# A change to a kernel

A Trainium2 kernel in Tile for eight cores. Each change is traced through the code before it is run; then its result is given, and at the end why.

## The inputs

From the reference program:

~~~python
D_MODEL = 2048
BATCH = 1
SEQ = 256
DEPTH = 1
RET_HEADS = 8
RET_DK = 128
RET_DV = 256
RET_CHUNK = 128
ROPE_BASE = 10000.0
SWA_Q_HEADS = 16
SWA_KV_HEADS = 4
SWA_HEAD_DIM = 64
SWA_WINDOW = 128
SWA_BLOCK = 128
D_FF = 5632
CONV_WIDTH = 3
RMS_EPS = 1e-6
RET_QK_W = RET_HEADS * RET_DK
RET_V_W = RET_HEADS * RET_DV
SWA_Q_W = SWA_Q_HEADS * SWA_HEAD_DIM
SWA_KV_W = SWA_KV_HEADS * SWA_HEAD_DIM
IN_WIDTHS = (RET_QK_W, RET_QK_W, RET_V_W, RET_V_W, SWA_Q_W, SWA_KV_W, SWA_KV_W, D_MODEL, D_MODEL)
IN_WIDTH = sum(IN_WIDTHS)
IN_SPLITS = tuple(int(s) for s in np.cumsum(IN_WIDTHS)[:-1])
kernel_name = "hybrid_retention_swa_sink_convffn"
_drawn_inputs = setup_float32
def setup_float32(seed: int = 0) -> dict:
    key = jax.random.key(0)
    ks = jax.random.split(key, 16)
    f = jnp.float32
    L = DEPTH
    def nrm(k, shape, scale):
        return jax.random.normal(k, shape, f) * scale
    return {
        "x": jax.random.normal(ks[0], (BATCH, SEQ, D_MODEL), f),
        "g_pre_mix": 1.0 + nrm(ks[1], (L, D_MODEL), 0.02),
        "w_in": nrm(ks[2], (L, D_MODEL, IN_WIDTH), D_MODEL ** -0.5),
        "w_ret_o": nrm(ks[3], (L, RET_V_W, D_MODEL), RET_V_W ** -0.5),
        "w_swa_o": nrm(ks[4], (L, SWA_Q_W, D_MODEL), SWA_Q_W ** -0.5),
        "w_out": nrm(ks[5], (L, D_MODEL, D_MODEL), D_MODEL ** -0.5),
        "swa_sinks": nrm(ks[6], (L, SWA_Q_HEADS), 0.5),
        "g_post_mix": 1.0 + nrm(ks[7], (L, D_MODEL), 0.02),
        "g_pre_ffn": 1.0 + nrm(ks[8], (L, D_MODEL), 0.02),
        "w_up": nrm(ks[9], (L, D_MODEL, 2 * D_FF), D_MODEL ** -0.5),
        "conv_w": nrm(ks[10], (L, CONV_WIDTH, 2 * D_FF), CONV_WIDTH ** -0.5),
        "conv_b": nrm(ks[11], (L, 2 * D_FF), 0.01),
        "w_down": nrm(ks[12], (L, D_FF, D_MODEL), D_FF ** -0.5),
        "g_post_ffn": 1.0 + nrm(ks[13], (L, D_MODEL), 0.02),
    }
def setup_float32(seed=0):
    import zlib
    import numpy as np
    out = dict(_drawn_inputs(seed))
    spreads = {}
    factors = {'swa_sinks': 5.094,
     'g_post_mix': 3.433,
     'g_pre_ffn': 3.452,
     'conv_b': 6.883,
     'g_post_ffn': 4.806}
    for name, (base, spread) in spreads.items():
        noise = np.random.default_rng([zlib.crc32(name.encode()), seed]).standard_normal(out[name].shape)
        drawn = base * np.exp(spread * noise) if base else spread * noise
        out[name] = __import__('jax').numpy.asarray(drawn.astype(out[name].dtype))
    for name, factor in factors.items():
        out[name] = (out[name] * factor).astype(out[name].dtype)
    return out
def setup_inputs():
    return {k: jnp.asarray(v).astype(jnp.bfloat16) for k, v in setup_float32(0).items()}
~~~

## The kernel

This version passes the check below.

~~~python
import ml_dtypes
import numpy as np
import concourse.bass as bass
from concourse import mybir
BF = mybir.dt.bfloat16
F32 = mybir.dt.float32
ACT = mybir.ActivationFunctionType
OP = mybir.AluOpType
AX = mybir.AxisListType
RG = [list(range(8))]
EPS = 1e-6
KT = 16
WAXES = ("core_a", "core_b", "hbm")
def input_shard_spec():
    return {
        "w_ret_o": (None, None, WAXES),
        "w_swa_o": (None, None, WAXES),
        "w_out": (None, WAXES, None),
        "w_down": (None, WAXES, None),
    }
def _tables():
    d = 128
    inv = 1.0 / (10000.0 ** (np.arange(0, d, 2, dtype=np.float64) / d))
    ang = np.arange(256, dtype=np.float64)[:, None] * inv[None, :]
    cos, sin = np.cos(ang).T, np.sin(ang).T
    trig = np.zeros((128, 2, 256), np.float32)
    trig[:64, 0], trig[64:, 0] = cos, cos
    trig[:64, 1], trig[64:, 1] = sin, -sin
    gam = 1.0 - 2.0 ** (-5.0 - np.arange(8, dtype=np.float64))
    k = np.arange(128)[:, None]
    q = np.arange(256)[None, :]
    rel = q - k
    dec = np.where(rel[None] >= 0, gam[:, None, None] ** np.maximum(rel, 0)[None], 0.0) * (128.0 ** -0.5)
    qi = np.arange(128)[:, None]
    kj = np.arange(128)[None, :]
    msk = np.zeros((128, 2, 128), np.float32)
    msk[:, 0] = np.where(kj > qi, 0.0, -1e30)
    msk[:, 1] = np.where(kj <= qi, 0.0, -1e30)
    ident = np.eye(128, dtype=np.float32)
    p = np.arange(128)
    blk = (p[:, None] // 8 == p[None, :] // 8).astype(np.float32) / 2048.0
    return trig.reshape(128, 512), dec.astype(np.float32), msk.reshape(128, 256), ident, blk
def kernel(tc, ins, outs):
    with (
        tc.sbuf_pool(name="wp", bufs=1) as wp,
        tc.sbuf_pool(name="sb", bufs=1) as sb,
        tc.sbuf_pool(name="tp", bufs=3) as tp,
        tc.psum_pool(name="ps", bufs=4) as pm,
        tc.psum_pool(name="pb", bufs=4) as pb,
    ):
        with tc.manual_schedule():
            _body(tc, ins, outs, wp, sb, tp, pm, pb)
def _body(tc, ins, outs, wp, sb, tp, pm, pb):
    nc = tc.nc
    x = ins["x"][0]
    w_in, w_up = ins["w_in"][0], ins["w_up"][0]
    w_ret_o, w_swa_o, w_out, w_down = (ins[n][0] for n in ("w_ret_o", "w_swa_o", "w_out", "w_down"))
    out = outs[0][0]
    V, S, T, G = nc.vector, nc.scalar, nc.tensor, nc.gpsimd
    trig_n, dec_n, msk_n, ident_n, blk_n = _tables()
    d_trig = nc.inline_tensor(trig_n, name="c_trig")
    d_dec = nc.inline_tensor(dec_n, name="c_dec")
    d_cst = nc.inline_tensor(np.concatenate([ident_n, blk_n], axis=1).astype(ml_dtypes.bfloat16), name="c_cst")
    d_msk = nc.inline_tensor(msk_n.astype(ml_dtypes.bfloat16), name="c_msk")
    def mm_ps(shape, dtype=F32):
        return pm.tile(shape, dtype, name="mm", tag="mm")
    def sbt(name, shape, dtype=BF, tag=None):
        return sb.tile(shape, dtype, name=name, tag=tag or name)
    def f256(name, shape=(128, 256)):
        return tp.tile(list(shape), F32, name=name, tag="f256", bufs=10)
    def b256(name):
        return tp.tile([128, 256], BF, name=name, tag="b256", bufs=5)
    xs = [sbt(f"x{h}", [128, 2048], tag=f"row{h}") for h in range(2)]
    cst = sbt("cst", [128, 256])
    grow = sbt("grow", [16, 128])
    msk = sbt("msk", [128, 256])
    trig = sbt("trig", [128, 2, 256], F32)
    idb = cst[:, 0:128]
    nc.sync.dma_start(out=xs[0][:], in_=x[0:128, :])
    nc.sync.dma_start(out=xs[1][:], in_=x[128:256, :])
    nc.scalar.dma_start(out=cst[:], in_=d_cst[:, :])
    nc.scalar.dma_start(out=grow[:], in_=ins["g_pre_mix"][0].rearrange("(k p) -> k p", p=128))
    nc.scalar.dma_start(out=trig[:], in_=d_trig[:, :].rearrange("p (t n) -> p t n", t=2))
    nc.scalar.dma_start(out=msk[:], in_=d_msk[:, :])
    ones = sbt("ones", [128, 128], F32)
    nhalf = sbt("nhalf", [128, 1], F32)
    sq0, sq1 = sbt("sq0", [128, 256]), sbt("sq1", [128, 256])
    V.memset(ones[:], 1.0)
    V.memset(nhalf[:], -0.5)
    V.memset(sq0[:], 0.0)
    V.memset(sq1[:], 0.0)
    e1 = [sbt(f"e1_{h}", [128, 8, 384]) for h in range(2)]
    r1 = [sbt(f"r1_{h}", [128, 8, 256]) for h in range(2)]
    h2 = [sbt(f"h2_{h}", [128, 8, 256]) for h in range(2)]
    r2 = [t[:, :, 0:256] for t in e1]
    yo = r1
    pidg = nc.gpsimd.partition_id()
    dec = sbt("dec", [128, 256], F32)
    snk = sbt("snk", [128, 2])
    pid = nc.sync.partition_id()
    chain = []
    def ld(out, in_, depth=2, after=()):
        d = nc.sync.dma_start(out=out, in_=in_)
        deps = [chain[-depth]] if depth and len(chain) >= depth else []
        for a in (*deps, *after):
            tc.add_manual_dep(d.ins, a.ins.name,
                              mybir.DependencyInfo(mybir.DependencyClass.Sync, mybir.DependencyReason.DATA),
                              reason="load order")
        chain.append(d)
        return d
    def cols(base, width, idx=None, k0=0, k1=KT):
        idx = pid if idx is None else idx
        return w_in[k0 * 128:k1 * 128, bass.ds(idx * width + base, width)].rearrange("(k p) c -> p k c", p=128)
    wa0 = wp.tile([128, KT, 512], BF, name="wa0", tag="wa0")
    wa1 = wp.tile([128, KT, 512], BF, name="wa1", tag="wa1")
    wa2 = wp.tile([128, KT, 512], BF, name="wa2", tag="wa2")
    wa3 = wp.tile([128, KT, 256], BF, name="wa3", tag="wa3")
    w_ro = wp.tile([128, 16, 256], BF, name="w_ro")
    w_so = wp.tile([128, 8, 256], BF, name="w_so")
    w_o = wp.tile([128, 2, 2048], BF, name="w_o")
    kvh = pid // 2
    w_k, w_q, w_sk, w_sq = (wa0[:, :, o:o + 128] for o in (0, 128, 256, 384))
    w_vs, w_g, w_gr, w_gs = wa1[:, :, 0:320], wa2[:, :, 0:256], wa2[:, :, 256:512], wa3[:]
    ld(w_k, cols(1024, 128), 0)
    ld(w_q, cols(0, 128), 0)
    ld(wa0[:, :, 256:320], cols(7168, 64, kvh), 0)
    ld(w_sq, cols(6144, 128))
    for k0 in (0, 8):
        ld(wa1[:, k0:k0 + 8, 0:256], cols(2048, 256, None, k0, k0 + 8))
    ld(wa1[:, :, 256:320], cols(7424, 64, kvh))
    for base, w in ((4096, w_g), (7680, w_gr), (9728, w_gs)):
        for k0 in (0, 8):
            ld(w[:, k0:k0 + 8, :], cols(base, 256, None, k0, k0 + 8))
    sd = nc.sync.dma_start
    crow = sbt("crow", [44, 128])
    consts = []
    def bcast_rows(name):
        t = sbt(name, [128, 256])
        g = ins[name][0].rearrange("(g c) -> g c", c=256)
        consts.append(lambda: sd(out=t[:], in_=g.partition_broadcast(16)))
        return t
    gpost, gpre, gpost2 = (bcast_rows(n) for n in ("g_post_mix", "g_pre_ffn", "g_post_ffn"))
    xr = [sbt(f"xr{h}", [128, 256]) for h in range(2)]
    for h in range(2):
        consts.append(lambda h=h: sd(out=xr[h][:], in_=x[bass.ds(pid * 16 + h * 128, 16), :].rearrange(
            "a (g c) -> a g c", g=8)))
    for src, nj, o in ((ins["conv_w"][0], 3, 0), (ins["conv_b"], 1, 33)):
        for s in range(2):
            r0 = o + s * 5 * nj
            consts.append(lambda src=src, nj=nj, s=s, r0=r0: sd(
                out=crow[r0:r0 + 5 * nj, :],
                in_=src[:, bass.ds(pid * 704 + 5632 * s, 640)].rearrange("j (b p) -> j b p", p=128)))
            r1_ = o + 10 * nj
            consts.append(lambda src=src, nj=nj, s=s, r0=r1_: sd(
                out=crow[r0:r0 + nj, s * 64:s * 64 + 64], in_=src[:, bass.ds(pid * 704 + 5632 * s + 640, 64)]))
    def some_consts(n):
        for _ in range(min(n, len(consts))):
            consts.pop(0)()
    for k0 in (0, 8):
        ld(w_ro[:, k0:k0 + 8, :], w_ret_o[k0 * 128:(k0 + 8) * 128, :].rearrange("(k p) c -> p k c", p=128))
        some_consts(2)
    ld(w_so[:], w_swa_o.rearrange("(k p) c -> p k c", p=128))
    some_consts(2)
    for kb in range(2):
        ld(w_o[:, kb, :], w_out[kb * 128:(kb + 1) * 128, :])
        some_consts(2)
    w_u = [None] * 3
    for i in range(3):
        c0 = (0, 256, 448)[i]
        t = wp.tile([128, KT, 512], BF, name=f"w_u{i}", tag=f"wa{(0, 2, 1)[i]}")
        for k0 in (0, 8):
            for s in range(2):
                ld(t[:, k0:k0 + 8, s * 256:s * 256 + 256],
                   w_up[k0 * 128:(k0 + 8) * 128, bass.ds(pid * 704 + (5632 * s + c0), 256)].rearrange(
                       "(k p) c -> p k c", p=128))
                some_consts(2)
        w_u[i] = t
    w_d = []
    for i in range(3):
        t = wp.tile([128, 2, 2048], BF, name=f"w_d{i}", tag="wa3" if i == 2 else f"w_d{i}")
        for j in range(2):
            kp = 64 if i == 2 and j == 1 else 128
            r0 = (2 * i + j) * 128
            ld(t[0:kp, j, :], w_down[r0:r0 + kp, :])
        w_d.append(t)
    hT = sbt("hT", [128, KT, 256])
    rbc = sbt("rbc", [128, 256], F32)
    trg = sbt("trg", [128, 2, 256], F32)
    gcol = sbt("gcol", [128, 16], F32)
    idf, blk = sbt("idf", [128, 128], F32), sbt("blk", [128, 128], F32)
    epsc = sbt("epsc", [128, 1], F32)
    rstd, rstdh, ssx = (sbt(n, [128, 2], F32) for n in ("rstd", "rstdh", "ssx"))
    snkf = sbt("snkf", [128, 2], F32)
    snd = [sbt(f"snd{h}", [128, 384]) for h in range(2)]
    s0, s1 = sbt("s0", [128, 256]), sbt("s1", [128, 128])
    vv = [sbt(f"vv{h}", [128, 256]) for h in range(2)]
    sv = [sbt(f"sv{h}", [128, 2, 64]) for h in range(2)]
    skT = sbt("skT", [128, 256])
    thg = [sbt(f"thg{n}", [128, 2, 2, 128], F32) for n in range(2)]
    def exch(cc, i, dst, src, **kw):
        inc = cc.remote_dma_broadcast_einops(dst, src, remote_sem=cc.sems[i], **kw)
        cc.wait_inc(cc.sems[i], inc, acquire=[dst])
    def allgather(cc, i, dst, src):
        exch(cc, i, dst[:], src[:], repeat="R p f -> S p R f")
    def scatter(cc, i, dst, src):
        exch(cc, i, dst[:], src[:].rearrange("p (g c) -> p g c", g=8), rearrange="R (S a) g c -> S (a g) R c")
    fillers = []
    def fill(n):
        while n > 0 and fillers:
            try:
                n -= next(fillers[0])
            except StopIteration:
                fillers.pop(0)
    def drain(g):
        for _ in g:
            pass
        if g in fillers:
            fillers.remove(g)
    def proj(w, lo, wd):
        p = mm_ps([128, wd])
        for k in range(KT):
            T.matmul(p[:], w[:, k, :], hT[:, k, lo:lo + wd], start=(k == 0), stop=(k == KT - 1))
        return p
    def gates(n, s):
        w = (w_gr, w_gs)[s]
        p = pb.tile([128, 2, 128], F32, name="gp", tag="big")
        for b in range(2):
            for k in range(KT):
                T.matmul(p[:, b, :], w[:, k, b * 128:(b + 1) * 128], hT[:, k, n * 128:(n + 1) * 128],
                         start=(k == 0), stop=(k == KT - 1))
                yield 1
        gt = f256("gt", (128, 2, 128))
        V.tensor_tensor(gt[:], p[:], rbc[:, n * 128:(n + 1) * 128].unsqueeze(1).to_broadcast([128, 2, 128]), OP.mult)
        S.activation(thg[n][:, s], gt[:], ACT.Tanh, scale=0.5)
        yield 0
    def rope_a(p):
        a, b = f256("rope_a"), f256("rope_b")
        V.tensor_tensor(a[:], p[:], trg[:, 0, :], OP.mult)
        V.tensor_tensor(b[0:64, :], p[64:128, :], trg[64:128, 1, :], OP.mult)
        V.tensor_tensor(b[64:128, :], p[0:64, :], trg[0:64, 1, :], OP.mult)
        return a, b
    def rope(p, name):
        a, b = rope_a(p)
        q = sbt(name, [128, 256])
        V.tensor_tensor(q[:], a[:], b[:], OP.add)
        return q
    sw = {}
    def swa_scores(n):
        nk = 128 * (n + 1)
        p = mm_ps([128, 2, 256])
        for j, sq in enumerate((sq0, sq1)):
            T.matmul(p[:, j, 0:nk], sq[:, n * 128:(n + 1) * 128], skT[:, 0:nk], start=True, stop=True)
        mk = msk[:, 256 - nk:256].unsqueeze(1).to_broadcast([128, 2, nk])
        sc = tp.tile([128, 2, 256], F32, name="sc", tag="sm", bufs=4)
        V.scalar_tensor_tensor(sc[:, :, 0:nk], p[:, :, 0:nk], 0.125, mk, OP.mult, OP.add)
        sw[n] = dict(nk=nk, sc=sc)
    def swa_max(n):
        s = sw[n]
        nk, sc = s["nk"], s["sc"]
        m, d, nm = (tp.tile([128, 2], F32, name=i) for i in ("m", "d", "nm"))
        V.tensor_reduce(m[:], sc[:, :, 0:nk], AX.X, OP.max)
        V.tensor_tensor(m[:], m[:], snkf[:], OP.max)
        V.tensor_scalar(nm[:], m[:], -1.0, None, OP.mult)
        V.tensor_tensor(d[:], snkf[:], m[:], OP.subtract)
        e = tp.tile([128, 2, 256], F32, name="e", tag="sm", bufs=4)
        sm, es = (tp.tile([128, 2], F32, name=i) for i in ("smx", "es"))
        for j in range(2):
            S.activation(e[:, j, 0:nk], sc[:, j, 0:nk], ACT.Exp, bias=nm[:, j:j + 1], accum_out=sm[:, j:j + 1])
        S.activation(es[:], d[:], ACT.Exp)
        s.update(e=e, sm=sm, es=es)
    def swa_norm(n):
        s = sw[n]
        nk, e, sm, es = s["nk"], s["e"], s["sm"], s["es"]
        V.tensor_tensor(sm[:], sm[:], es[:], OP.add)
        V.reciprocal(sm[:], sm[:])
        pp = tp.tile([128, 2, 256], BF, name="pp", tag="smb", bufs=4)
        for j in range(2):
            V.tensor_scalar(pp[:, j, 0:nk], e[:, j, 0:nk], sm[:, j:j + 1], None, OP.mult)
        s["pp"] = pp
    def swa_trans(n):
        pp = sw[n]["pp"]
        pt = mm_ps([128, 2, 2, 128], BF)
        for j in range(2):
            for c in range(n + 1):
                T.transpose(pt[:, j, c, :], pp[:, j, c * 128:(c + 1) * 128], idb)
        pT = tp.tile([128, 2, 2, 128], BF, name="pT", tag="smb", bufs=4)
        S.copy(pT[:, :, 0:n + 1, :], pt[:, :, 0:n + 1, :])
        sw[n]["pT"] = pT
    def swa_out(n):
        pT = sw[n]["pT"]
        po = mm_ps([128, 2, 128])
        for j in range(2):
            for c in range(n + 1):
                T.matmul(po[:, j, :], sv[c][:].rearrange("p a c -> p (a c)"), pT[:, j, c, :],
                         start=(c == 0), stop=(c == n))
        S.copy(snd[n][0:64, 256:384], po[0:64, 0, :])
        S.copy(snd[n][64:128, 256:384], po[64:128, 1, :])
    rt_ = {}
    def ret_gate(n):
        p = mm_ps([128, 256])
        for k in range(KT):
            T.matmul(p[:], hT[:, k, n * 128:(n + 1) * 128], w_g[:, k, :], start=(k == 0), stop=(k == KT - 1))
        th, g2 = f256("th"), f256("g2")
        S.activation(th[:], p[:], ACT.Tanh, scale=rstdh[:, n:n + 1])
        V.scalar_tensor_tensor(g2[:], th[:], 1.0, p[:], OP.add, OP.mult)
        rt_[n] = dict(g2=g2)
    def ret_out(n):
        po = mm_ps([128, 256])
        if n == 0:
            T.matmul(po[:], s0[:, 0:128], vv[0][:], start=True, stop=True)
        else:
            T.matmul(po[:], s0[:, 128:256], vv[0][:], start=True, stop=False)
            T.matmul(po[:], s1[:], vv[1][:], start=False, stop=True)
        ss = tp.tile([128, 1], F32, name="ss")
        jk = b256("jk")
        S.activation(jk[:], po[:], ACT.Square, accum_out=ss[:])
        V.tensor_scalar(ss[:], ss[:], 1.0 / 256, EPS, OP.mult, OP.add)
        G.tensor_tensor(ss[:], ss[:], nhalf[:], OP.pow)
        rt_[n].update(po=po, ss=ss)
    def ret_scale(n):
        r = rt_[n]
        ss = r["ss"]
        V.tensor_tensor(ss[:], ss[:], rstdh[:, n:n + 1], OP.mult)
        rt = b256("rt")
        V.scalar_tensor_tensor(rt[:], r["po"][:], ss[:], r["g2"][:], OP.mult, OP.mult)
        r["rt"] = rt
    def ret_trans(n):
        rt = rt_[n]["rt"]
        pt = mm_ps([128, 2, 128], BF)
        for c in range(2):
            T.transpose(pt[:, c, :], rt[:, c * 128:(c + 1) * 128], idb)
        V.tensor_copy(snd[n][:, 0:256], pt[:].rearrange("p a c -> p (a c)"))
    mxs = {}
    def mix_in(n):
        pr = mm_ps([128, 2, 128])
        for b in range(2):
            for k in range(16):
                T.matmul(pr[:, b, :], w_ro[:, k, b * 128:(b + 1) * 128],
                         e1[n][:, k // 2, (k % 2) * 128:(k % 2 + 1) * 128], start=(k == 0), stop=(k == 15))
        m1 = f256("m1", (128, 2, 128))
        V.scalar_tensor_tensor(m1[:], thg[n][:, 0], 1.0, pr[:], OP.add, OP.mult)
        psw = mm_ps([128, 2, 128])
        for b in range(2):
            for k in range(8):
                T.matmul(psw[:, b, :], w_so[:, k, b * 128:(b + 1) * 128],
                         e1[n][:, k, 256:384], start=(k == 0), stop=(k == 7))
        m2 = f256("m2", (128, 2, 128))
        V.scalar_tensor_tensor(m2[:], thg[n][:, 1], 1.0, psw[:], OP.add, OP.mult)
        mx = tp.tile([128, 2, 128], BF, name="mx", tag="b256", bufs=5)
        V.tensor_tensor(mx[:], m1[:], m2[:], OP.add)
        mxs[n] = mx
    def evict4(part, nb, pw, scale=None):
        o = part[:, nb * 512:(nb + 1) * 512]
        if nb % 2 == 0:
            if scale is None:
                S.copy(o, pw[:])
            else:
                S.activation(o, pw[:], ACT.Copy, scale=scale)
        elif scale is None:
            V.tensor_copy(o, pw[:])
        else:
            V.tensor_scalar(o, pw[:], scale, None, OP.mult)
    def mix_out(cc, n):
        mx = mxs[n]
        part = sbt(f"part{n}", [128, 2048], tag=f"row{n}")
        for nb in range(4):
            pw = pb.tile([128, 512], F32, name="big", tag="big")
            for kb in range(2):
                T.matmul(pw[:], mx[:, kb, :], w_o[:, kb, nb * 512:(nb + 1) * 512], start=(kb == 0), stop=(kb == 1))
            evict4(part, nb, pw, 0.5)
        scatter(cc, 2 + n, r1[n], part)
    def rowsum(src):
        py = mm_ps([128, 256])
        for r in range(8):
            T.matmul(py[:], idb, src[:, r, :], start=(r == 0), stop=(r == 7))
        return py
    def rowstat(src):
        jk = b256("jk2")
        ss = tp.tile([128, 1], F32, name="ss2")
        rs = tp.tile([128, 1], F32, name="rs2")
        S.activation(jk[:], src, ACT.Square, accum_out=ss[:])
        yield rs
        pss = mm_ps([128, 1])
        T.matmul(pss[:], blk[:], ss[:], start=True, stop=True)
        V.tensor_scalar(rs[:], pss[:], EPS, None, OP.add)
        G.tensor_tensor(rs[:], rs[:], nhalf[:], OP.pow)
        yield rs
    x2 = [sbt(f"x2_{n}", [128, 256], F32) for n in range(2)]
    def norm1(cc, n):
        py = rowsum(r1[n])
        st = rowstat(py[:])
        next(st)
        yield
        rs = next(st)
        yield
        t = f256("t1")
        V.scalar_tensor_tensor(t[:], py[:], rs[:], gpost[:], OP.mult, OP.mult)
        V.tensor_tensor(x2[n][:], t[:], xr[n][:], OP.add)
        st = rowstat(x2[n][:])
        next(st)
        yield
        rs = next(st)
        yield
        hh = b256("hh")
        V.scalar_tensor_tensor(hh[:], x2[n][:], rs[:], gpre[:], OP.mult, OP.mult)
        yield
        pt = mm_ps([128, 2, 128], BF)
        for c in range(2):
            T.transpose(pt[:, c, :], hh[:, c * 128:(c + 1) * 128], idb)
        s2 = sbt(f"s2_{n}", [128, 256])
        V.tensor_copy(s2[:].rearrange("p (b g a) -> p b g a", b=2, g=8), pt[:].rearrange("p b (a g) -> p b g a", g=8))
        allgather(cc, 4 + n, h2[n], s2)
        yield
    ust = sbt("us", [128, 11, 258], tag="us")
    us = [ust[:, b, :] for b in range(11)]
    aT = [sbt(f"aT{h}", [128, 6, 128]) for h in range(2)]
    cc_ = sbt("ccol", [128, 44], F32)
    def ccol(j, b):
        if b < 10:
            c = (j * 5 if j < 3 else 33) + b % 5 + (b // 5) * (15 if j < 3 else 5)
        else:
            c = 30 + j if j < 3 else 43
        return cc_[:, c:c + 1]
    def up_block(n, b):
        if b < 10:
            c = b % 5
            t = w_u[c // 2]
            o = (64 if c == 4 else (c % 2) * 128) + (b // 5) * 256
        else:
            t, o = w_u[2], 192
        p = pb.tile([128, 128], F32, name="up", tag="big")
        for k in range(KT):
            g, cb_ = k // 2, k % 2
            T.matmul(p[:], t[:, k, o:o + 128], h2[n][:, :, cb_ * 128 + g * 16:cb_ * 128 + g * 16 + 16],
                     start=(k == 0), stop=(k == KT - 1))
        o = n * 128
        S.copy(us[b][:, o + 2:o + 130], p[:])
        c0, c1, c2 = (tp.tile([128, 128], F32, name=i, tag="f128", bufs=12) for i in ("c0", "c1", "c2"))
        S.activation(c0[:], p[:], ACT.Identity, scale=ccol(2, b), bias=ccol(3, b))
        V.scalar_tensor_tensor(c1[:], us[b][:, o + 1:o + 129], ccol(1, b), c0[:], OP.mult, OP.add)
        V.scalar_tensor_tensor(c2[:], us[b][:, o:o + 128], ccol(0, b), c1[:], OP.mult, OP.add)
        return c2
    def up_pair(n, b):
        if b < 5:
            cg = up_block(n, b + 5)
            cv = up_block(n, b)
            ge = tp.tile([128, 128], F32, name="ge", tag="f128", bufs=12)
            S.activation(ge[:], cg[:], ACT.Gelu_apprx_tanh)
            V.tensor_tensor(aT[n][:, b, :], ge[:], cv[:], OP.mult)
        else:
            cm = up_block(n, 10)
            ge = tp.tile([128, 128], F32, name="ge", tag="f128", bufs=12)
            S.activation(ge[0:64, :], cm[64:128, :], ACT.Gelu_apprx_tanh)
            V.tensor_tensor(aT[n][0:64, 5, :], ge[0:64, :], cm[0:64, :], OP.mult)
    pds = {}
    def ffn_down(n, nb):
        if n not in pds:
            pds[n] = sbt(f"pard{n}", [128, 2048], tag=f"row{n}")
        pw = pb.tile([128, 512], F32, name="big", tag="big")
        for kb in range(6):
            kp = 128 if kb < 5 else 64
            T.matmul(pw[:], aT[n][0:kp, kb, :], w_d[kb // 2][0:kp, kb % 2, nb * 512:(nb + 1) * 512],
                     start=(kb == 0), stop=(kb == 5))
        evict4(pds[n], nb, pw)
    def norm2(c2_, n):
        py = rowsum(r2[n])
        st = rowstat(py[:])
        next(st)
        yield
        rs = next(st)
        yield
        t = f256("t1")
        V.scalar_tensor_tensor(t[:], py[:], rs[:], gpost2[:], OP.mult, OP.mult)
        o = sbt(f"o_{n}", [128, 256])
        V.tensor_tensor(o[:], t[:], x2[n][:], OP.add)
        allgather(c2_, 2 + n, yo[n], o)
        nc.sync.dma_start(
            out=out[n * 128:(n + 1) * 128, :].rearrange("(r a) (g c) -> (a g) r c", a=16, g=8), in_=yo[n][:])
        yield
    with tc.collective(replica_groups=RG, sems=6, shared_outs=[t[:] for t in (*e1, *r1, *h2)]) as cc:
        nc.gpsimd.dma_start(out=dec[:], in_=d_dec[bass.ds(pidg, 1), :, :].rearrange("o p n -> p (o n)"))
        nc.gpsimd.dma_start(out=snk[:], in_=ins["swa_sinks"][0, bass.ds(pidg * 2, 2)].partition_broadcast(128))
        V.tensor_copy(idf[:], cst[:, 0:128])
        junk = sbt("junk", [128, 2048], tag="us")
        def stat(h):
            V.tensor_scalar(rstd[:, h:h + 1], ssx[:, h:h + 1], 1.0 / 2048, EPS, OP.mult, OP.add)
            G.tensor_tensor(rstd[:, h:h + 1], rstd[:, h:h + 1], nhalf[:], OP.pow)
        for h in range(2):
            S.activation(junk[:], xs[h][:], ACT.Square, accum_out=ssx[:, h:h + 1])
        pts = {}
        for h in range(2):
            for kk in range(2):
                pt = (pm if h == 0 else pb).tile([128, 8, 128], BF, name="xt", tag="mm" if h == 0 else "big")
                for j in range(8):
                    k = kk * 8 + j
                    T.transpose(pt[:, j, :], xs[h][:, k * 128:(k + 1) * 128], idb)
                if h == 0 and kk == 0:
                    pg = mm_ps([128, 16], BF)
                    T.transpose(pg[:], grow[:], idb[0:16, 0:16])
                    V.tensor_copy(gcol[:], pg[:])
                V.tensor_tensor(hT[:, kk * 8:kk * 8 + 8, h * 128:(h + 1) * 128], pt[:],
                                gcol[:, kk * 8:kk * 8 + 8].unsqueeze(2).to_broadcast([128, 8, 128]), OP.mult)
                if h == 1:
                    stat(kk)
        pk = proj(w_k, 0, 256)
        for h in range(2):
            dg = tp.tile([128, 128], F32, name="dg", tag="f128", bufs=12)
            V.tensor_scalar(dg[:], idf[:], rstd[:, h:h + 1], None, OP.mult)
            pr_ = mm_ps([128, 128])
            T.matmul(pr_[:], ones[:], dg[:], start=True, stop=True)
            S.copy(rbc[:, h * 128:(h + 1) * 128], pr_[:])
        V.tensor_scalar(rstdh[:], rstd[:], 0.5, None, OP.mult)
        V.tensor_tensor(trg[:], trig[:], rbc[:].unsqueeze(1).to_broadcast([128, 2, 256]), OP.mult)
        kT = rope(pk, "kT")
        pq = proj(w_q, 0, 256)
        qT = rope(pq, "qT")
        V.tensor_copy(wa0[:, :, 320:384], wa0[:, :, 256:320])
        psk = proj(w_sk, 0, 256)
        V.tensor_tensor(skT[:], psk[:], rbc[:], OP.mult)
        psq = proj(w_sq, 0, 256)
        V.tensor_tensor(sq0[0:64, :], psq[0:64, :], rbc[0:64, :], OP.mult)
        V.tensor_tensor(sq1[64:128, :], psq[64:128, :], rbc[64:128, :], OP.mult)
        V.tensor_copy(snkf[:], snk[:])
        p = mm_ps([128, 256])
        T.matmul(p[:], kT[:, 0:128], qT[:], start=True, stop=True)
        V.tensor_tensor(s0[:], p[:], dec[:], OP.mult)
        p = mm_ps([128, 128])
        T.matmul(p[:], kT[:, 128:256], qT[:, 128:256], start=True, stop=True)
        V.tensor_tensor(s1[:], p[:], dec[:, 0:128], OP.mult)
        swa_scores(0)
        swa_scores(1)
        swa_max(0)
        swa_max(1)
        for h in range(2):
            p = pb.tile([128, 320], F32, name="vs", tag="big")
            for k in range(KT):
                T.matmul(p[:], hT[:, k, h * 128:(h + 1) * 128], w_vs[:, k, :], start=(k == 0), stop=(k == KT - 1))
            if h == 0:
                swa_norm(0)
            S.activation(vv[h][:], p[:, 0:256], ACT.Copy, scale=rstd[:, h:h + 1])
            V.tensor_scalar(sv[h][:], p[:, 256:320].unsqueeze(1).to_broadcast([128, 2, 64]), rstd[:, h:h + 1], None,
                            OP.mult)
        swa_norm(1)
        swa_trans(0)
        swa_trans(1)
        ret_gate(0)
        swa_out(0)
        ret_out(0)
        swa_out(1)
        ret_scale(0)
        ret_gate(1)
        ret_trans(0)
        allgather(cc, 0, e1[0], snd[0])
        ret_out(1)
        fillers += [gates(0, 0), gates(0, 1), gates(1, 0), gates(1, 1)]
        fill(28)
        ret_scale(1)
        ret_trans(1)
        allgather(cc, 1, e1[1], snd[1])
        fill(36)
        V.tensor_copy(blk[:], cst[:, 128:256])
        fill(12)
        mix_in(0)
        fill(16)
        mix_out(cc, 0)
        pc = mm_ps([128, 44], BF)
        T.transpose(pc[:], crow[:], idb[0:44, 0:44])
        V.tensor_copy(cc_[:], pc[:])
        V.memset(ust[:, :, 0:2], 0.0)
        fill(200)
        n1 = norm1(cc, 0)
        mix_in(1)
        next(n1)
        mix_out(cc, 1)
        for _ in n1:
            pass
        V.tensor_copy(w_u[2][:, :, 256:320], w_u[2][:, :, 448:512])
        n1 = norm1(cc, 1)
        up_pair(0, 0)
        next(n1)
        up_pair(0, 1)
        next(n1)
        next(n1)
        up_pair(0, 2)
        next(n1)
        next(n1)
        up_pair(0, 3)
        for _ in n1:
            pass
        up_pair(0, 4)
        up_pair(0, 5)
    with tc.collective(replica_groups=RG, sems=4, shared_outs=[t[:] for t in (*e1, *r1)]) as cc:
        for b in range(6):
            up_pair(1, b)
        for nb in range(4):
            ffn_down(0, nb)
        scatter(cc, 0, r2[0], pds[0])
        ffn_down(1, 0)
        ffn_down(1, 1)
        n2 = norm2(cc, 0)
        next(n2)
        ffn_down(1, 2)
        next(n2)
        ffn_down(1, 3)
        next(n2)
        scatter(cc, 1, r2[1], pds[1])
        for _ in norm2(cc, 1):
            pass
~~~

## The check

Each version is built for the chip and then run in the instruction-level simulator with its race detector on. The run must end, and the outputs must be finite and agree with the reference within bounds. A version can fail by a data race, a semaphore race, a deadlock, NaN or inf, wrong values, a read of memory that it has not written, or a refusal by the build. The simulator fills memory that was never written with NaN and refuses most reads of bytes that still belong to an earlier tile. Tile gives a tile its slot at its first write; tiles of one tag take their slots in the order in which the code first writes them, while other ready work may be reordered; a deadlock over slots is found when the kernel is built.

## Change 1, to the kernel above

~~~diff
--- before.py
+++ after.py
@@ -124,13 +124,11 @@
     ld(w_k, cols(1024, 128), 0)
     ld(w_q, cols(0, 128), 0)
     ld(wa0[:, :, 256:320], cols(7168, 64, kvh), 0)
-    ld(w_sq, cols(6144, 128))
-    for k0 in (0, 8):
-        ld(wa1[:, k0:k0 + 8, 0:256], cols(2048, 256, None, k0, k0 + 8))
-    ld(wa1[:, :, 256:320], cols(7424, 64, kvh))
-    for base, w in ((4096, w_g), (7680, w_gr), (9728, w_gs)):
+    ld(wa1[:, :, 256:320], cols(7424, 64, kvh), 3)
+    ld(w_sq, cols(6144, 128), 3)
+    for base, w in ((2048, wa1[:, :, 0:256]), (4096, w_g), (7680, w_gr), (9728, w_gs)):
         for k0 in (0, 8):
-            ld(w[:, k0:k0 + 8, :], cols(base, 256, None, k0, k0 + 8))
+            ld(w[:, k0:k0 + 8, :], cols(base, 256, None, k0, k0 + 8), 3 if base < 5000 else 2)
     sd = nc.sync.dma_start
     crow = sbt("crow", [44, 128])
     consts = []
@@ -158,37 +156,39 @@
             consts.pop(0)()
     for k0 in (0, 8):
         ld(w_ro[:, k0:k0 + 8, :], w_ret_o[k0 * 128:(k0 + 8) * 128, :].rearrange("(k p) c -> p k c", p=128))
-        some_consts(2)
     ld(w_so[:], w_swa_o.rearrange("(k p) c -> p k c", p=128))
-    some_consts(2)
     for kb in range(2):
         ld(w_o[:, kb, :], w_out[kb * 128:(kb + 1) * 128, :])
-        some_consts(2)
-    w_u = [None] * 3
-    for i in range(3):
-        c0 = (0, 256, 448)[i]
-        t = wp.tile([128, KT, 512], BF, name=f"w_u{i}", tag=f"wa{(0, 2, 1)[i]}")
-        for k0 in (0, 8):
-            for s in range(2):
-                ld(t[:, k0:k0 + 8, s * 256:s * 256 + 256],
-                   w_up[k0 * 128:(k0 + 8) * 128, bass.ds(pid * 704 + (5632 * s + c0), 256)].rearrange(
-                       "(k p) c -> p k c", p=128))
-                some_consts(2)
-        w_u[i] = t
-    w_d = []
-    for i in range(3):
-        t = wp.tile([128, 2, 2048], BF, name=f"w_d{i}", tag="wa3" if i == 2 else f"w_d{i}")
-        for j in range(2):
-            kp = 64 if i == 2 and j == 1 else 128
-            r0 = (2 * i + j) * 128
-            ld(t[0:kp, j, :], w_down[r0:r0 + kp, :])
-        w_d.append(t)
+    some_consts(5)
+    w_u, w_d = [None] * 3, [None] * 3
+    def ffn_loads():
+        for i in range(3):
+            c0 = (0, 256, 448)[i]
+            t = w_u[i] = wp.tile([128, KT, 512], BF, name=f"w_u{i}", tag=f"wa{(0, 2, 1)[i]}")
+            for k0 in (0, 8):
+                for s in range(2):
+                    yield lambda **kw: ld(
+                        t[:, k0:k0 + 8, s * 256:s * 256 + 256],
+                        w_up[k0 * 128:(k0 + 8) * 128, bass.ds(pid * 704 + (5632 * s + c0), 256)].rearrange(
+                            "(k p) c -> p k c", p=128), **kw)
+        for i in range(3):
+            t = w_d[i] = wp.tile([128, 2, 2048], BF, name=f"w_d{i}", tag="wa3" if i == 2 else f"w_d{i}")
+            for j in range(2):
+                kp = 64 if i == 2 and j == 1 else 128
+                r0 = (2 * i + j) * 128
+                yield lambda **kw: ld(t[0:kp, j, :], w_down[r0:r0 + kp, :], **kw)
+    ffn_ld = ffn_loads()
+    def load_more(n, after=()):
+        for i in range(n):
+            f = next(ffn_ld, None)
+            if f is not None:
+                f(after=after if i == 0 else ())
+                some_consts(1)
     hT = sbt("hT", [128, KT, 256])
     rbc = sbt("rbc", [128, 256], F32)
     trg = sbt("trg", [128, 2, 256], F32)
     gcol = sbt("gcol", [128, 16], F32)
     idf, blk = sbt("idf", [128, 128], F32), sbt("blk", [128, 128], F32)
-    epsc = sbt("epsc", [128, 1], F32)
     rstd, rstdh, ssx = (sbt(n, [128, 2], F32) for n in ("rstd", "rstdh", "ssx"))
     snkf = sbt("snkf", [128, 2], F32)
     snd = [sbt(f"snd{h}", [128, 384]) for h in range(2)]
@@ -303,7 +303,7 @@
         th, g2 = f256("th"), f256("g2")
         S.activation(th[:], p[:], ACT.Tanh, scale=rstdh[:, n:n + 1])
         V.scalar_tensor_tensor(g2[:], th[:], 1.0, p[:], OP.add, OP.mult)
-        rt_[n] = dict(g2=g2)
+        rt_.setdefault(n, {}).update(g2=g2)
     def ret_out(n):
         po = mm_ps([128, 256])
         if n == 0:
@@ -316,7 +316,7 @@
         S.activation(jk[:], po[:], ACT.Square, accum_out=ss[:])
         V.tensor_scalar(ss[:], ss[:], 1.0 / 256, EPS, OP.mult, OP.add)
         G.tensor_tensor(ss[:], ss[:], nhalf[:], OP.pow)
-        rt_[n].update(po=po, ss=ss)
+        rt_.setdefault(n, {}).update(po=po, ss=ss)
     def ret_scale(n):
         r = rt_[n]
         ss = r["ss"]
@@ -330,13 +330,14 @@
         for c in range(2):
             T.transpose(pt[:, c, :], rt[:, c * 128:(c + 1) * 128], idb)
         V.tensor_copy(snd[n][:, 0:256], pt[:].rearrange("p a c -> p (a c)"))
-    mxs = {}
+    mxs, marks = {}, {}
     def mix_in(n):
         pr = mm_ps([128, 2, 128])
         for b in range(2):
             for k in range(16):
                 T.matmul(pr[:, b, :], w_ro[:, k, b * 128:(b + 1) * 128],
                          e1[n][:, k // 2, (k % 2) * 128:(k % 2 + 1) * 128], start=(k == 0), stop=(k == 15))
+        yield
         m1 = f256("m1", (128, 2, 128))
         V.scalar_tensor_tensor(m1[:], thg[n][:, 0], 1.0, pr[:], OP.add, OP.mult)
         psw = mm_ps([128, 2, 128])
@@ -349,17 +350,12 @@
         mx = tp.tile([128, 2, 128], BF, name="mx", tag="b256", bufs=5)
         V.tensor_tensor(mx[:], m1[:], m2[:], OP.add)
         mxs[n] = mx
+        yield
     def evict4(part, nb, pw, scale=None):
         o = part[:, nb * 512:(nb + 1) * 512]
         if nb % 2 == 0:
-            if scale is None:
-                S.copy(o, pw[:])
-            else:
-                S.activation(o, pw[:], ACT.Copy, scale=scale)
-        elif scale is None:
-            V.tensor_copy(o, pw[:])
-        else:
-            V.tensor_scalar(o, pw[:], scale, None, OP.mult)
+            return S.copy(o, pw[:]) if scale is None else S.activation(o, pw[:], ACT.Copy, scale=scale)
+        return V.tensor_copy(o, pw[:]) if scale is None else V.tensor_scalar(o, pw[:], scale, None, OP.mult)
     def mix_out(cc, n):
         mx = mxs[n]
         part = sbt(f"part{n}", [128, 2048], tag=f"row{n}")
@@ -367,8 +363,11 @@
             pw = pb.tile([128, 512], F32, name="big", tag="big")
             for kb in range(2):
                 T.matmul(pw[:], mx[:, kb, :], w_o[:, kb, nb * 512:(nb + 1) * 512], start=(kb == 0), stop=(kb == 1))
-            evict4(part, nb, pw, 0.5)
+            last = evict4(part, nb, pw, 0.5)
+            yield
         scatter(cc, 2 + n, r1[n], part)
+        marks[f"rs{n}"] = last
+        yield
     def rowsum(src):
         py = mm_ps([128, 256])
         for r in range(8):
@@ -408,7 +407,7 @@
         for c in range(2):
             T.transpose(pt[:, c, :], hh[:, c * 128:(c + 1) * 128], idb)
         s2 = sbt(f"s2_{n}", [128, 256])
-        V.tensor_copy(s2[:].rearrange("p (b g a) -> p b g a", b=2, g=8), pt[:].rearrange("p b (a g) -> p b g a", g=8))
+        marks[f"ag{n}"] = V.tensor_copy(s2[:].rearrange("p (b g a) -> p b g a", b=2, g=8), pt[:].rearrange("p b (a g) -> p b g a", g=8))
         allgather(cc, 4 + n, h2[n], s2)
         yield
     ust = sbt("us", [128, 11, 258], tag="us")
@@ -440,18 +439,28 @@
         V.scalar_tensor_tensor(c1[:], us[b][:, o + 1:o + 129], ccol(1, b), c0[:], OP.mult, OP.add)
         V.scalar_tensor_tensor(c2[:], us[b][:, o:o + 128], ccol(0, b), c1[:], OP.mult, OP.add)
         return c2
-    def up_pair(n, b):
+    def up_gen(n, b):
+        m = 128 if b < 5 else 64
         if b < 5:
-            cg = up_block(n, b + 5)
-            cv = up_block(n, b)
-            ge = tp.tile([128, 128], F32, name="ge", tag="f128", bufs=12)
-            S.activation(ge[:], cg[:], ACT.Gelu_apprx_tanh)
-            V.tensor_tensor(aT[n][:, b, :], ge[:], cv[:], OP.mult)
+            cg = up_block(n, b + 5)[:]
+            yield
+            cv = up_block(n, b)[:]
         else:
             cm = up_block(n, 10)
-            ge = tp.tile([128, 128], F32, name="ge", tag="f128", bufs=12)
-            S.activation(ge[0:64, :], cm[64:128, :], ACT.Gelu_apprx_tanh)
-            V.tensor_tensor(aT[n][0:64, 5, :], ge[0:64, :], cm[0:64, :], OP.mult)
+            cv, cg = cm[0:64, :], cm[64:128, :]
+        ge = tp.tile([128, 128], F32, name="ge", tag="f128", bufs=12)
+        S.activation(ge[0:m, :], cg, ACT.Gelu_apprx_tanh)
+        V.tensor_tensor(aT[n][0:m, b, :], ge[0:m, :], cv, OP.mult)
+        yield
+    def up_pairs(n, *bs):
+        for b in bs:
+            yield from up_gen(n, b)
+    def run(g, n=99):
+        for _ in range(n):
+            try:
+                next(g)
+            except StopIteration:
+                return
     pds = {}
     def ffn_down(n, nb):
         if n not in pds:
@@ -511,98 +520,120 @@
             S.copy(rbc[:, h * 128:(h + 1) * 128], pr_[:])
         V.tensor_scalar(rstdh[:], rstd[:], 0.5, None, OP.mult)
         V.tensor_tensor(trg[:], trig[:], rbc[:].unsqueeze(1).to_broadcast([128, 2, 256]), OP.mult)
+        V.tensor_copy(snkf[:], snk[:])
         kT = rope(pk, "kT")
         pq = proj(w_q, 0, 256)
         qT = rope(pq, "qT")
-        V.tensor_copy(wa0[:, :, 320:384], wa0[:, :, 256:320])
-        psk = proj(w_sk, 0, 256)
-        V.tensor_tensor(skT[:], psk[:], rbc[:], OP.mult)
-        psq = proj(w_sq, 0, 256)
-        V.tensor_tensor(sq0[0:64, :], psq[0:64, :], rbc[0:64, :], OP.mult)
-        V.tensor_tensor(sq1[64:128, :], psq[64:128, :], rbc[64:128, :], OP.mult)
-        V.tensor_copy(snkf[:], snk[:])
+        psk = mm_ps([64, 256])
+        for k in range(KT):
+            T.matmul(psk[:], wa0[:, k, 256:320], hT[:, k, :], start=(k == 0), stop=(k == KT - 1))
+        V.tensor_tensor(skT[0:64, :], psk[:], rbc[0:64, :], OP.mult)
+        V.tensor_tensor(skT[64:128, :], psk[:], rbc[0:64, :], OP.mult)
         p = mm_ps([128, 256])
         T.matmul(p[:], kT[:, 0:128], qT[:], start=True, stop=True)
         V.tensor_tensor(s0[:], p[:], dec[:], OP.mult)
         p = mm_ps([128, 128])
         T.matmul(p[:], kT[:, 128:256], qT[:, 128:256], start=True, stop=True)
         V.tensor_tensor(s1[:], p[:], dec[:, 0:128], OP.mult)
-        swa_scores(0)
-        swa_scores(1)
-        swa_max(0)
-        swa_max(1)
-        for h in range(2):
+        psq = proj(w_sq, 0, 256)
+        V.tensor_tensor(sq0[0:64, :], psq[0:64, :], rbc[0:64, :], OP.mult)
+        V.tensor_tensor(sq1[64:128, :], psq[64:128, :], rbc[64:128, :], OP.mult)
+        def vs_gen(h):
             p = pb.tile([128, 320], F32, name="vs", tag="big")
             for k in range(KT):
                 T.matmul(p[:], hT[:, k, h * 128:(h + 1) * 128], w_vs[:, k, :], start=(k == 0), stop=(k == KT - 1))
-            if h == 0:
-                swa_norm(0)
+                if k == 7:
+                    yield
             S.activation(vv[h][:], p[:, 0:256], ACT.Copy, scale=rstd[:, h:h + 1])
             V.tensor_scalar(sv[h][:], p[:, 256:320].unsqueeze(1).to_broadcast([128, 2, 64]), rstd[:, h:h + 1], None,
                             OP.mult)
+            yield
+        vs0, vs1 = vs_gen(0), vs_gen(1)
+        next(vs0)
+        swa_scores(0)
+        swa_max(0)
+        next(vs1)
+        swa_scores(1)
+        swa_norm(0)
+        swa_max(1)
+        next(vs0)
+        swa_trans(0)
         swa_norm(1)
-        swa_trans(0)
+        ret_out(0)
+        next(vs1)
+        swa_out(0)
+        ret_gate(0)
+        ret_scale(0)
         swa_trans(1)
-        ret_gate(0)
-        swa_out(0)
-        ret_out(0)
+        ret_out(1)
         swa_out(1)
-        ret_scale(0)
-        ret_gate(1)
+        fillers += [gates(0, 0), gates(0, 1), gates(1, 0), gates(1, 1)]
+        fill(8)
         ret_trans(0)
         allgather(cc, 0, e1[0], snd[0])
-        ret_out(1)
-        fillers += [gates(0, 0), gates(0, 1), gates(1, 0), gates(1, 1)]
-        fill(28)
+        ret_gate(1)
         ret_scale(1)
+        fill(56)
+        V.tensor_copy(blk[:], cst[:, 128:256])
+        m0 = mix_in(0)
+        next(m0)
         ret_trans(1)
         allgather(cc, 1, e1[1], snd[1])
-        fill(36)
-        V.tensor_copy(blk[:], cst[:, 128:256])
-        fill(12)
-        mix_in(0)
+        next(m0)
         fill(16)
-        mix_out(cc, 0)
+        mo = mix_out(cc, 0)
+        load_more(1)
+        run(mo)
+        load_more(4, [marks["rs0"]])
+        fill(200)
+        n1 = norm1(cc, 0)
+        m0 = mix_in(1)
+        next(m0)
+        next(n1)
+        next(m0)
+        mo = mix_out(cc, 1)
+        next(n1)
+        next(mo)
+        next(mo)
+        next(n1)
+        run(mo)
+        next(n1)
         pc = mm_ps([128, 44], BF)
         T.transpose(pc[:], crow[:], idb[0:44, 0:44])
         V.tensor_copy(cc_[:], pc[:])
         V.memset(ust[:, :, 0:2], 0.0)
-        fill(200)
-        n1 = norm1(cc, 0)
-        mix_in(1)
-        next(n1)
-        mix_out(cc, 1)
-        for _ in n1:
-            pass
+        run(n1)
+        load_more(99, [marks["ag0"]])
         V.tensor_copy(w_u[2][:, :, 256:320], w_u[2][:, :, 448:512])
         n1 = norm1(cc, 1)
-        up_pair(0, 0)
-        next(n1)
-        up_pair(0, 1)
-        next(n1)
-        next(n1)
-        up_pair(0, 2)
-        next(n1)
-        next(n1)
-        up_pair(0, 3)
-        for _ in n1:
-            pass
-        up_pair(0, 4)
-        up_pair(0, 5)
+        u = up_pairs(0, 0, 1, 2, 3)
+        next(n1)
+        run(u, 1)
+        next(n1)
+        run(u, 2)
+        next(n1)
+        run(u, 1)
+        next(n1)
+        run(u, 1)
+        next(n1)
+        run(u, 1)
+        run(n1)
+        run(u)
     with tc.collective(replica_groups=RG, sems=4, shared_outs=[t[:] for t in (*e1, *r1)]) as cc:
-        for b in range(6):
-            up_pair(1, b)
+        run(up_pairs(1, 0, 1))
+        run(up_pairs(0, 4, 5))
+        run(up_pairs(1, 2, 3))
         for nb in range(4):
             ffn_down(0, nb)
         scatter(cc, 0, r2[0], pds[0])
+        run(up_pairs(1, 4, 5))
+        n2 = norm2(cc, 0)
         ffn_down(1, 0)
+        next(n2)
         ffn_down(1, 1)
-        n2 = norm2(cc, 0)
         next(n2)
         ffn_down(1, 2)
-        next(n2)
+        run(n2)
         ffn_down(1, 3)
-        next(n2)
         scatter(cc, 1, r2[1], pds[1])
-        for _ in norm2(cc, 1):
-            pass
+        run(norm2(cc, 1))
~~~

### Trace

1. The diff, hunk by hunk.
 - Load hunk: `w_sq` and the `wa1` loads are reordered, with depth 3 for these and `w_g`.
 - Constants and FFN hunk: the interleaved `some_consts(2)` calls become one `some_consts(5)`. `w_u`/`w_d` loads move into the generator `ffn_loads`, driven by `load_more`, which pops one constant per load. `epsc` goes.
 - `rt_` becomes `setdefault`, since `ret_out` may now precede `ret_gate`.
 - `mix_in`, `mix_out` and `up_pair` become generators. `evict4` returns its instruction, and `marks` holds instructions.
 - Main body: `psk` becomes `[64, 256]` without the column copy. `vs_gen`, gates, norms and the `crow` transpose are reordered, and three `load_more` calls appear.
 - Second collective: `up_pairs(0, 4, 5)` moves in, and `ffn_down` and `norm2` interleave.

2. Load hunk. `ld(wa1[:, :, 256:320], cols(7424, 64, kvh), 3)` is the fourth entry in `chain`, so `chain[-3]` is the `w_k` load. The next, `w_sq`, depends on `w_q`. All dependencies point backwards on the chain. Columns written: `wa1` 0:256 and 256:320, `wa0` 0:128, 128:256, 256:320 and 384:512. Columns 320:384 of `wa0` are now unwritten, and `w_sk` would cover them, but the new `psk` reads only `wa0[:, k, 256:320]`. That closes.

3. New `psk`. `skT[64:128, :]` is written from `psk[:]` and `rbc[0:64, :]`, both inputs starting at partition 0, one from PSUM and one from SBUF. The Trainium skill's VectorE page ties its hang to two SBUF inputs in different quadrants; here there is one SBUF input. `rbc` rows are equal across partitions, since a ones matrix made them, so the values match. Closed.

4. `ffn_loads` closures. Does `t`, `k0` or `s` bind late? `load_more` calls `f` directly after `next(ffn_ld, None)`, before the generator resumes, so each lambda sees its own values. `after=()` and a mark list both pass through `**kw` to `ld`. Total 12 + 6 = 18 loads.

5. Slots of tags `wa0`, `wa2`. After `load_more(1)` and `load_more(4, ...)`, five loads are issued: four of `w_u0` (tag `wa0`) and the first of `w_u1` (tag `wa2`). Is `w_gr` in `wa2` still to be read? Gates give 32 counted yields each; `fill` has taken 8 + 56 + 16 = 80, so `gates(1, 0)` still has 16 matmuls on `w_gr`, traced after that load. A tile's release follows all its accessors, and the remaining matmuls need nothing from the new load: they are PE work and the load sits on the sync queue. The load waits, and PE goes on. No cycle shows here.

6. Constants. Whose bytes does the `crow` transpose read? The list `consts`: `bcast_rows` appends three (`gpost`, `gpre`, `gpost2`), `xr` appends two, and the conv loops append 2 sources × 2 values of `s` × 2 = 8. Total 13. Order of the last eight:
 - `conv_w`, s=0: rows 0:15, then rows 30:33 columns 0:64.
 - `conv_w`, s=1: rows 15:30, then rows 30:33 columns 64:128.
 - `conv_b`, s=0: rows 33:38, then row 43 columns 0:64.
 - `conv_b`, s=1: rows 38:43, then row 43 columns 64:128.

7. Pops before the transpose. `some_consts(5)` takes the three gains and both `xr`; 8 remain. `load_more(1)` takes one: rows 0:15. `load_more(4, [marks["rs0"]])` takes four: rows 30:33 left, rows 15:30, rows 30:33 right, rows 33:38. Three remain: row 43 left, rows 38:43, row 43 right. No other call to `some_consts` stands before `T.transpose(pc[:], crow[:], idb[0:44, 0:44])`.

8. Does a later line still supply them in time? The next popper is `load_more(99, [marks["ag0"]])`, printed after `V.tensor_copy(cc_[:], pc[:])` and after `run(n1)`. Dependencies follow trace order, so those three DMAs are writers after a reader and wait for the transpose; they cannot feed it. They also depend on no memory that would bring them forward. `crow` has its own tag and no memset. In the passing code `some_consts(2)` ran at every early load, emptying the list before the transpose; that supply has gone.

9. What is read. `crow[:]` takes all 44 partitions and 128 columns. Rows 38 to 43 are unwritten at that point on every schedule. They are moved to `pc` columns 38 to 43, then to `cc_`, where `ccol(3, b)` for b = 5 to 9 uses columns 38 to 42 and b = 10 uses column 43. So besides the read itself, the biases of the gate half would be NaN from the fill.

10. Remaining places, briefly. `mm` slots: `po` of `ret_out(1)` lives until `ret_scale(1)`, and three more `mm` tiles (`swa_out(1)`, `ret_trans(0)`, `ret_gate(1)`) are made before it: four of four, which fits. In `norm1(cc, 0)`, `py` lives beside `psw` and one `pss`, under four. `big`: the two `vs` tiles close before `gates` opens one.

11. `up_gen` with b=5 keeps m=64 and the same `cm[64:128, :]` source. `up_pairs(0, 4, 5)` runs before `ffn_down(0, nb)`, which reads `aT[0]`. Block n=1 takes its two leading columns from `us` 128:130, written by block n=0. For b=4, 9 and 10 those come from `up_pairs(0, 4, 5)`, which precede `up_pairs(1, 4, 5)`; for b=0 to 3 and 5 to 8 they come from the first collective. Closed. `norm2` has three yields beyond start, run by `next`, `next` and `run`. `rt_.setdefault` holds both halves before `ret_scale`.

12. Weighing. The `crow` read of step 9 is certain, independent of timing, and nothing else traced fails earlier. It is a read of never-written SBUF; the same bytes hold the NaN fill, so NaN on the way is the neighbouring description, ranked second. The forecast is a failure at the transpose of `crow`, as a read of memory that was never written.

Verdict before the run: it reads memory that it has not written, or goes out of bounds (chance of passing: 3 in 100).

### Result

The version read memory that it had not written, or went out of bounds.

~~~text
concourse.bass_interp.WorkerFailure: Worker process crashed during simulation: 1 (exit code 1), 2 (exit code 1), 3 (exit code 1), 4 (exit code 1), 5 (exit code 1), 6 (exit code 1), 7 (exit code 1), 8 (exit code 1)
Worker 1 raised RuntimeError: Attempt to read data for sbuf tensor thg0_198 (id: 56) accessed memory that's uninitialized
(The other workers' errors are in this exception's `raised`, and on stderr.)
~~~

## Trying a fix

Worker 1's line names `thg0_198`, the gate tile `thg[0]`. `fill(8)` and `fill(56)` supply 64 counted yields, exactly the 32 matmuls each of `gates(0, 0)` and `gates(0, 1)`. `fill` stops with `gates(0, 1)` suspended at its last `yield 1`, before the `ACT.Tanh` that writes `thg[0][:, 1]`. The second `next(m0)` reads that half for `m2`; `fill(16)` would write it only afterwards. The change lowered the count before this read from 28 + 36 + 12 = 76 to 64. A repair can supply one more count: the zero-valued tail then runs first, followed by one matmul of `gates(1, 0)`. The supply slip of steps 7 to 9 also stands: three `crow` constants remain unpopped before its transpose. Raising `some_consts(5)` by three empties the list of 13 in time.

~~~diff
--- before.py
+++ after.py
@@ -160,5 +160,5 @@
     for kb in range(2):
         ld(w_o[:, kb, :], w_out[kb * 128:(kb + 1) * 128, :])
-    some_consts(5)
+    some_consts(8)
     w_u, w_d = [None] * 3, [None] * 3
     def ffn_loads():
@@ -574,5 +574,5 @@
         ret_gate(1)
         ret_scale(1)
-        fill(56)
+        fill(57)
         V.tensor_copy(blk[:], cst[:, 128:256])
         m0 = mix_in(0)
~~~

Both halves of `thg[0]` are written before `m1` and `m2`, and 8 + 1 + 4 pops fill all 44 rows of `crow` before its transpose. The accumulator of `gates(1, 0)` stays open over `mix_out(cc, 0)`, as it already did in the passing kernel, so the `big` slots should hold. The main risk is another fault in the reordered exchanges or loads that the early stop hid. Chance of passing: 85 in 100.

The patched version passed the check.

The run confirms that both mends together are enough: the read of `thg0` is gone, and no read of unwritten `crow` rows shows. Neither hunk was run alone, and the patched version was not run on a chip. The patch cures both faults. It gives up a little: three constants are again issued ahead of the FFN loads, and one matmul of `gates(1, 0)` moves ahead of `mix_in(0)`. Another place to mend is the tail's position in `gates`, since `fill(57)` stays tied to the count.

## Why change 1 failed

The rule comes from the message and the code: for most reads of SBUF, the read of `thg0` here included, the line that reads must come after the line that writes. A generator's tail is issued only on the resume after its last counted yield, so a budget that ends on that yield leaves the result unwritten. Before the change, the budget ahead of `mix_in(0)` ran twelve past that point.

A chip would be harmed too: by the code `m2` would use whatever bytes lay in `thg0`, so the SWA gate for half 0 is garbage (not run).

The trace in hindsight. The outcome was reached by a wrong cause. Step 12 decided it: "a failure at the transpose of `crow`" is false; the run stopped at an earlier read. Step 5 counted 8 + 56 + 16 = 80 correctly, yet did not ask where 8 + 56 = 64 leaves the tail of `gates(0, 1)`.

Step 8's "`some_consts(2)` ran at every early load" is false: it followed the `w_ro`, `w_so`, `w_o` and `w_u` loads, and none of the loads before them.

The `crow` fault is real by the code, as steps 6 to 9 count it, but no printed message names it. The patched version lacks it. Step 5's "No cycle shows here" for `wa2` stands: a deadlock over slots is found when the kernel is built, the failing version reached the simulator, and the patched version passes with the same five loads traced ahead of the last 15 matmuls of `gates(1, 0)`.

To carry over. When a change re-budgets work drawn from generators, count whether the code after a generator's last counted yield has been issued before the first line that reads its result, a budget that ends exactly on that yield included.
